# A change to a kernel

A Trainium2 kernel in raw Bass. Each change is traced through the code before it is run; then its result is given, and at the end why.

## The inputs

From the reference program:

~~~python
D_MODEL = 1024
BATCH = 1
SEQ = 512
DEPTH = 1
CHUNK = 64
MIX_WIDTH = D_MODEL
LRU_WIDTH = MIX_WIDTH // 2
ATT_WIDTH = MIX_WIDTH - LRU_WIDTH
LRU_BLOCKS = 8
LRU_BLOCK_W = LRU_WIDTH // LRU_BLOCKS
CONV_W = 4
LRU_C = 8.0
ATT_HEADS = 8
ATT_HEAD_DIM = ATT_WIDTH // ATT_HEADS
Q_BLOCK = 128
D_FF = -(-8 * D_MODEL // (3 * 256)) * 256
IN_COLS = 2 * LRU_WIDTH + 3 * ATT_WIDTH
EPS = 1e-6
GRID_W = 64
HEAD_DIM = 64
NA_HEADS = 8
NA_KH_MAX = 8
NA_KW = 16
NA_QBLK = 16
NA_BAND = 2 * NA_KW
NA_W = NA_HEADS * HEAD_DIM
GQA_HEADS = 8
GQA_KV_HEADS = 2
GQA_QBLK = 128
ROPE_THETA = 10000.0
GQA_Q_W = GQA_HEADS * HEAD_DIM
GQA_KV_W = GQA_KV_HEADS * HEAD_DIM
MEM_TOKENS = 256
MEM_HEADS = 4
MEM_HEAD_DIM = 128
MEM_W = MEM_HEADS * MEM_HEAD_DIM
N_BRANCH = 3
BRANCH_WIDTH = 512
GATE_W = N_BRANCH * D_MODEL
IN_W = 3 * NA_W + GQA_Q_W + 2 * GQA_KV_W + MEM_W + GATE_W
N_EXPERTS = 16
EC_CAPACITY_FACTOR = 2
D_FF_EXPERT = 1024
LN_EPS = 1e-5
RMS_EPS = 1e-6
NEG_INF = -1e30
def setup_inputs(seed=0):
    out = dict(first_inputs(seed))
    for name, value in second_inputs(seed + 1).items():
        if name != "x":
            out[name + "_2"] = value
    return out
def setup_inputs(seed=0):
    import zlib
    import numpy as np
    out = dict(_drawn_inputs(seed))
    spreads = {}
    factors = {'b_rg': 8.0,
     'b_ig': 8.0,
     'b_gate_2': 8.0,
     'na_rpb_2': 28.167,
     'gqa_q_gain_2': 8.0,
     'gqa_k_gain_2': 8.0,
     'ln2_b_2': 2.751}
    for name, (base, spread) in spreads.items():
        noise = np.random.default_rng([zlib.crc32(name.encode()), seed]).standard_normal(out[name].shape)
        drawn = base * np.exp(spread * noise) if base else spread * noise
        out[name] = __import__('jax').numpy.asarray(drawn.astype(out[name].dtype))
    for name, factor in factors.items():
        out[name] = (out[name] * factor).astype(out[name].dtype)
    return out
~~~

## The kernel

This version passes the check below. Parts that the changes do not touch are left out, as marked.

~~~python
from contextlib import ExitStack
import numpy as np
import concourse.bass as bass
from concourse import mybir
P = 128
S = 512
D = 1024
KT = D // P
TT = S // P
UC = 256
DFF = 2816
E = 16
# ... lines 13 to 16 left out
RS = 8
# ... lines 18 to 25 left out
C_ID, C_LT, C_NEG, C_NAM, C_ONE, C_TC = 0, 128, 256, 384, 480, 608
C_EPS6, C_EPS5, C_COS, C_SIN, C_IOTA = 612, 613, 614, 742, 870
C_N1 = C_IOTA
C_N = C_IOTA + S
V_GMIX, V_GFFN, V_CW, V_CB, V_BRG, V_BIG, V_LAM, V_GLRU, V_GATT, V_BG, V_GQ = 0, 8, 16, 32, 36, 40, 44, 48, 52, 56, 80
V_N = 80 + 128
class Step:
    def __init__(self, kind, counts, after=None, kw=None, dst=None, src=None,
                 u=None, w=None, c0=0, K=KT, mode=None, evac=None, nt=S, row0=0, who=(), r0=0,
                 dh=None, dl=None, nf=0, T=TT, k0=0, cols=UC, scale=None, perm=False, f32=False, const=1.0, n0=0,
                 d=0, grow=None, rows=None,
                 att=None, h=0, half=0, n=0, hs=(), qt=(), nkt=(), a=None):
        self.kind, self.counts, self.after, self.kw, self.dst, self.src = kind, counts, after, kw, dst, src
        self.u, self.w, self.c0, self.K, self.mode, self.evac = u, w, c0, K, mode, evac
        self.nt, self.row0, self.who, self.r0 = nt, row0, who, r0
        self.dh, self.dl, self.nf, self.T, self.scale = dh, dl, nf, T, scale
        self.perm, self.f32, self.const, self.n0 = perm, f32, const, n0
        self.d, self.grow, self.rows = d, grow, rows
# ... lines 44 to 48 left out
    at = {}
    for st in plan:
        st.at = dict(at)
        for s, n in st.counts.items():
            at[s] = at.get(s, 0) + n
        st.end = dict(at)
    return at
def build(nc, x, w_in, w_out, w_ffn_in, w_ffn_out, mem, w_in2, w_memkv, w_branch, w_out2, w_router,
# ... lines 57 to 59 left out
    def at(name, kb, shape, dt=F32):
        return nc.alloc_sbuf_tensor_at(name, shape, dt, offset=base + int(kb * 1024), align_bytes=32)
    def sem(name):
        return ctx.enter_context(nc.semaphore(name))
    XH = at("XH", 0, [P, KT, S], F32R)
    XL = at("XL", 16, [P, KT, S], F32R)
# ... lines 66 to 71 left out
    XN = at("XN", 64, [P, TT, D])
# ... lines 73 to 93 left out
    RAW = at("RAW", R0, [P, 2, KT * UC])
# ... lines 95 to 99 left out
    YT = at("YT", R0 + 40, [P, TT, 512])
# ... lines 101 to 112 left out
    LNC = at("LNC", 180.9375, [P, 2, KT])
    GT = at("GT", 72, [P, 2, 2, S])
    MG = at("MG", R0 + 48, [P, KT, S])
    X = at("X", 160.5, [P, TT, D])
    B48 = at("B48", 160.5, [P, 8, 8, 48])
    CST = at("CST", 176.5, [P, C_N1])
    VEC = at("VEC", 180, [P, V_N])
    ST = at("ST", 181, [P, 128])
# ... lines 121 to 132 left out
    SS = at("SS", 24, [P, 2, S], F32R)
# ... lines 134 to 137 left out
    YHM = at("YHM", 56, [P, 2, D], F32R)
    YLM = at("YLM", 197.5, [P, 2, D], F32R)
    IOTA = at("IOTA", 205.5, [P, S])
    GCOL = at("GCOL", 180.8125, [P, E])
    ICOL = at("ICOL", 180.875, [P, E])
    LN2R = at("LN2R", 0, [P, 2, D])
# ... lines 144 to 151 left out
    ps = [ctx.enter_context(nc.psum_tensor(f"bank{i}", [P, 512], F32)) for i in range(8)]
    LIN, SB, TR, PV = ps[0:3], ps[3:5], ps[5:7], ps[7]
    TXB = [TR[0], TR[1], SB[0], SB[1]]
    ident = CST[:, C_ID:C_ID + P]
    wr_rows = CST[:, C_NEG:C_NEG + KT * E].rearrange("p (k e) -> p k e", e=E)
    TX8 = [TR[0], TR[1], SB[0], SB[1], LIN[1], LIN[2], LIN[0], TR[0]]
    ones = CST[:, C_ONE:C_ONE + P]
    def vec(c, n=1):
        return VEC[:, c:c + n]
# ... lines 161 to 172 stand in the diff
    rows2_in = sem("rows2_in")
    wr_in = sem("wr_in")
    lnc_in = sem("lnc_in")
    def wait(e, name, values, less=0):
        v = values.get(name, 0) - less
        if v > 0:
            e.wait_ge(s[name], v)
    plan = []
# ... lines 181 to 183 left out
    def add(kind, counts, **kw):
        st = Step(kind, counts, **kw)
        plan.append(st)
        return st
    def unit(w, c0, K, mode, evac, dst=None, src="x", nt=S, row0=0, k0=0, split=False, **kw):
# ... lines 189 to 204 left out
        st = add("unit", counts, u=len(units), w=w, c0=c0, K=K, mode=mode, evac=evac, dst=dst, src=src,
                 nt=nt, row0=row0, who=sh, r0=len(results), k0=k0, cols=512 if mode == "wide" else UC, kw=kw)
        units.append(st)
        take_banks(st)
        st.now = (0,) if split else range(nres)
# ... lines 210 to 223 left out
    def tx(src, dh, dl, nf, T, scale=None, perm=False, f32=False, const=1.0, **kw):
        st = add("tx", dict(tx_ps=nf, tx_hi=nf, tx_lo=0 if f32 else nf), src=src, dh=dh, dl=dl, nf=nf,
                 T=T, scale=scale, perm=perm, f32=f32, const=const, n0=len(txs), kw=kw)
# ... lines 227 to 233 stand in the diff
        mine = []
        narrow.append(True)
        def s_step(i):
            h, half = divmod(i, halves)
            if kind == "stick":
                half = halves - 1 - half
# ... lines 240 to 272 left out
    def memk(j):
        return lambda: unit(w_memkv[0], UC * j, KT, "F", "copy", dst=lambda r: MKT[:, 2 * j + r, :], src="m", nt=M)
    def memv(j):
# ... lines 276 to 282 stand in the diff
            tx(MEMT, MH, ML, KT, 2, landed=(mem_in, 16))
    lxu = plan[-1]
    conv = add("conv", dict(conv=1), after=lxu)
    for j in range(2):
        unit(win, 512 + UC * j, KT, "F", "copy", dst=lambda r, j=j: LG[:, 2 * j + r, :])
# ... lines 288 to 304 left out
        st = add("lnorm", dict(res=1, evA=1, yn=1), after=qkv[1], who=["act"], r0=len(results))
# ... lines 306 to 312 left out
    last = attention("stick", 4, 4, fill, lambda i: qkv[i // 8])
    rms(YT, YT, 512, after=last)
# ... lines 315 to 318 left out
    rms(X, XN, D, after=plan[-1])
    memv(0)()
    tx(XN, XH, XL, KT, TT, scale=V_GFFN, feeds="x")
    for f0, nf in ((0, 8), (8, 8), (16, 6)):
# ... lines 323 to 345 left out
    def whole(part):
        args, kw = part
# ... lines 348 to 376 left out
    tx(GQT, QG, None, 4, TT, f32=True, const=0.125, loose=True)
    tx(KVT, KG, None, 2, TT, f32=True, twice=True, loose=True)
# ... lines 379 to 386 left out
    for f, j in ((branch, 0), (branch, 1), (gate, 2), (branch, 2), (gate, 3), (branch, 3)):
        whole(f(2, j))
        if f is branch and j == 0:
            add("reload", {})
    y_done = (na_last, gl, ml)
    add("msplit", dict(ms_hi=KT, ms_lo=KT), after=plan[-1])
    for k0 in (0, 4):
# ... lines 394 to 400 stand in the diff
    a = d = 0
    for st, r in results:
# ... lines 403 to 407 left out
    for st in txs:
# ... lines 409 to 424 left out
        def link(self, ins):
            ins.then_inc(self.s, 1)
            self.n += 1
            self.e.wait_ge(self.s, self.n)
# ... lines 429 to 496 left out
        return engine.tensor_tensor(kk[:, :, i::2], two[:, 0, 8:10], two[:, 1, 8:10], op)
    def tokens_first(st, f, bank, dst):
        t, g = divmod(f, 2)
        return bank.rearrange("p (f c) -> p f c", c=P), dst[:, 4 * g:4 * g + 4, t * P:t * P + P]
    def layer_norm_act(act, end):
        wait(act, "ms", end)
        nc.scalar.activation(ST[:, 4:8], ST[:, 97:105:2], ACT.Sqrt,
                             bias=CST[:, C_EPS5:C_EPS5 + 1]).then_inc(s["sd"], 1)
    def layer_norm_stats(link, tiles):
        V = nc.vector
        for t in tiles:
            V.bn_stats(ST[:, 48 + 12 * t:54 + 12 * t], X[:, t, 0:512])
            link(V.bn_stats(ST[:, 54 + 12 * t:60 + 12 * t], X[:, t, 512:1024]))
    def layer_norm_dve(dve, link, end, rows_, landed, value):
        V = nc.vector
        layer_norm_stats(link, range(TT))
        layer_norm_moments(dve, end)
        dve.wait_ge(landed, value)
        for t in range(TT):
            link(V.scalar_tensor_tensor(X[:, t, :], X[:, t, :], ST[:, 96 + 2 * t:97 + 2 * t],
                                        rows_[:, 0, :], ALU.subtract, ALU.mult))
            V.scalar_tensor_tensor(X[:, t, :], X[:, t, :], ST[:, 8 + t:9 + t],
                                   rows_[:, 1, :], ALU.mult, ALU.add).then_inc(s["nrm"], 1)
    def layer_norm_moments(dve, end):
        V = nc.vector
        for t in range(TT):
            ins = V.bn_aggr(ST[:, 96 + 2 * t:98 + 2 * t],
                            ST[:, 48 + 12 * t:60 + 12 * t].rearrange("p (i c) -> p i c", i=2))
        ins.then_inc(s["ms"], 1)
        wait(dve, "sd", end)
        V.reciprocal(ST[:, 8:12], ST[:, 4:8]).then_inc(s["rc"], 1)
        wait(dve, "rc", end)
        wait(dve, "ms", end)
    QUADS, CH, NX = E // QE, 24, len(ONCE)
    ring_in = [sem(f"ring_in{i}") for i in range(RS)]
    once_in = {n: sem(f"once_in{n}") for n in ONCE}
    ringed = [n for n in range(NX + RS) if n not in ONCE]
    (used, oht, ssr, gth, xsc, ev_lo, ev, su, hm, tp, hc, yh, yl, sct, acc) = (
        sem(n) for n in "used oht ssr gth xsc ev_lo ev su hm tp hc yh yl sct acc".split())
# ... lines 536 to 541 stand in the diff
    def quads(e, body):
        body(0, True, False)
# ... lines 544 to 553 left out
    def experts_sp(sp):
        wait(sp, "w_lo", total)
        wait(sp, "pv", total)
        def load(p, n, first):
            i, c = divmod(n, CH)
            slot = weight_slot(n, first)
            landed = once_in[n] if place(n, first) is None else ring_in[place(n, first) % RS]
# ... lines 561 to 568 left out
        def body(p, first, last):
            if first:
                for n in ringed:
                    load(p, n, first)
                wait(sp, "res", total)
                for n in ONCE:
                    load(p, n, first)
            for n in range(NX + RS if first else 0, 2 * CH):
# ... lines 577 to 590 stand in the diff
        wait(act, "pv", total)
        act.dma_start(IOTA[:, :], consts[:, C_IOTA:C_IOTA + S]).then_inc(moe_in, 16)
        act.wait_ge(lnc_in, 32)
        for k in range(0, KT, 2):
            act.wait_ge(s["xt_ps"], k + 1)
            A(X2T[:, k, :], TX8[k][:, :], ACT.Identity, scale=LNC[:, 0, k:k + 1],
              bias=LNC[:, 1, k:k + 1]).then_inc(s["xtA"], 1)
        act.wait_ge(s["lgp"], 1)
        A(LGP[:, :], PV[:, :], ACT.Copy).then_inc(s["lgc"], 1)
# ... lines 600 to 606 stand in the diff
                A(YHM[:, e, 512 * h:512 * h + 512], YB[e][h][:, :], ACT.Copy,
                  scale=GCOL[:, bass.ds(x, 1)]).then_inc(yh, 1)
        def body(p, first, last):
            for n in range(2 * CH):
# ... lines 611 to 615 left out
                if n == 0:
                    for d in range(KT):
                        act.wait_ge(gth, 4 * p + d // 2 + 1)
                        A(XS[:, d, :, :], XG[d // 2][:, d % 2 * 256:d % 2 * 256 + 256].rearrange(
                            "p (e c) -> p e c", e=QE), ACT.Identity, scale=LNC[:, 0, d:d + 1],
                          bias=LNC[:, 1, d:d + 1]).then_inc(xsc, 1)
# ... lines 622 to 627 left out
                if c in (9, 17):
# ... lines 629 to 631 left out
                    A(SG[:, :], GUS[:, 0:DFE], ACT.Silu).then_inc(su, 1)
                if c in (11, 19):
                    act.wait_ge(tp, x + c // 8)
                    if first and n == 11:
                        wait(act, "xal", total)
                    A(HT[:, c // 8 - 1, :, :], HB[:, :].rearrange("p (f c) -> p f c", c=CAP),
                      ACT.Copy).then_inc(hc, 1)
                if c == 20:
# ... lines 640 to 648 stand in the diff
            dve.wait_ge(s["xt_ps"], k + 1)
            V.tensor_scalar(X2T[:, k, :], TX8[k][:, :], LNC[:, 0, k:k + 1], LNC[:, 1, k:k + 1], ALU.mult,
                            ALU.add).then_inc(s["xtD"], 1)
        dve.wait_ge(s["lg2"], 1)
        lg = LIN[0][:, 0:TT * E].rearrange("p (t e) -> p t e", e=E)
        link(V.tensor_reduce(ST[:, 0:4], lg, AX, ALU.max))
        V.tensor_tensor(LGT[:, :, :], lg, ST[:, 0:4].unsqueeze(2).to_broadcast([P, TT, E]),
                        ALU.subtract).then_inc(s["lgs"], 1)
# ... lines 657 to 678 left out
        V.tensor_copy(IDX[:, CAP:2 * CAP], IDU[:, :]).then_inc(s["top"], 1)
# ... lines 680 to 688 left out
        V.tensor_copy(IDB[:, 512:1024], TR[1][:, :]).then_inc(s["icc"], 1)
# ... lines 690 to 701 left out
        def accumulate(g, k):
            dve.wait_ge(sct, 8 * g + k + 1)
            xs = X[:, k // 2, 512 * (k % 2):512 * (k % 2) + 512]
            V.tensor_tensor(xs, TR[k % 2][:, :], xs, ALU.add).then_inc(acc, 1)
        def body(p, first, last):
            for n in range(2 * CH):
# ... lines 708 to 724 left out
                if c == 12:
                    if first and i == 0:
                        wait(dve, "xal", total)
                    else:
                        dve.wait_ge(sct, 8 * (2 * p + i))
# ... lines 730 to 732 left out
                    ins.then_inc(ssr, 1)
                if n == 14 and not last:
                    dve.wait_ge(gth, 4 * p + 4)
                    one_hot_tokens(p + 1)
# ... lines 737 to 759 stand in the diff
            g = slice(32 * (k % 4), 32 * (k % 4) + 32)
            ins = T.matmul(PV[g, :], WR[:, k, :], X2T[:, k, :], start=k < 4, stop=k >= 4)
        ins.then_inc(s["lgp"], 1)
        pe.wait_ge(s["lgc"], 1)
        for t in range(TT):
            ins = T.matmul(LIN[0][:, E * t:E * t + E], LGP[:, t * P:t * P + P], SEL[:, :], start=True, stop=True)
        ins.then_inc(s["lg2"], 1)
        pe.wait_ge(s["af"], 1)
# ... lines 768 to 788 left out
        def scatter(g, k, experts):
            t, c = slice(k // 2 * P, k // 2 * P + P), slice(512 * (k % 2), 512 * (k % 2) + 512)
            if k == 0:
                pe.wait_ge(yh, 2 * experts)
                pe.wait_ge(yl, 2 * experts)
                pe.wait_ge(ssr, g + 1)
            if k >= 2:
                pe.wait_ge(acc, 8 * g + k - 1)
            for e in range(2):
# ... lines 798 to 808 stand in the diff
                else:
                    pe.wait_ge(ring_in[r % RS], 16 * (2 * CH // RS * p + r // RS + 1))
# ... lines 811 to 851 left out
            if not last:
                pe.wait_ge(yl, 2 * (QE * p + 3))
                pe.wait_ge(ev, 4 * (QE * p + 4))
                gather(p + 1)
# ... lines 856 to 863 stand in the diff
    def _(sp):
        for t in range(TT):
            sp.dma_start(X[:, t, :], xv[t]).then_inc(x_in[t], 16)
        for st in plan:
            if st.kind == "unit":
                u, K = st.u, st.K
                if u >= 2:
                    sp.wait_ge(s["w_lo"], u - 1)
                dst = RAW[:, u % 2, :K * st.cols].rearrange("p (k c) -> p k c", c=st.cols)
# ... lines 873 to 876 left out
                else:
                    src = st.w[st.row0:st.row0 + K * P, st.c0:st.c0 + st.cols].rearrange("(k p) c -> p k c", p=P)
                    for h in range(2):
                        kk = slice(h * K // 2, (h + 1) * K // 2)
                        sp.dma_start(dst[:, kk, :], src[:, kk, :]).then_inc(raw_in[u % 2], 16)
                if u == 1:
                    sp.dma_start(MEMT[:, :, :], mem[0].rearrange("(t p) d -> p t d", p=P)).then_inc(mem_in, 16)
            elif st is router:
                experts_sp(sp)
    @block.gpsimd
    def _(pool):
# ... lines 888 to 903 stand in the diff
                wait(pool, "evD", st.at)
                pool.dma_start(GFIN[:, :], rows[0].partition_broadcast(P)).then_inc(rows_in, 16)
            elif st.kind == "save":
                wait(pool, "nrm", st.at)
                pool.dma_start(xd, X[:, :, :]).then_inc(s["saved"], 16)
            elif st.kind == "reload":
                wait(pool, "res", st.at)
                pool.dma_start(X[:, :, :], xd).then_inc(xre_in, 16)
# ... lines 912 to 916 left out
            elif st is ln1:
                wait(pool, "res", st.at)
                for i in range(2):
                    pool.dma_start(LNR[:, i, :], rows[1 + i].partition_broadcast(P)).then_inc(rows_in, 16)
            elif st is router:
                for t in range(TT):
                    pool.wait_ge(s["x2h"], t + 1)
                    nc.gpsimd.tensor_tensor(X2L[:, t, :], X[:, t, :], X2H[:, t, :].bitcast(F32),
                                            ALU.subtract).then_inc(s["x2l"], 1)
                pool.wait_ge(rows_in, 48)
                pool_chain.link(nc.gpsimd.tensor_scalar(LNR[:, :, :], LNR[:, :, :], ALPHA, 1.0, ALU.mult, ALU.mult))
# ... lines 928 to 936 stand in the diff
                pool.wait_ge(win_in, 16 * 16)
                for r in range(8):
                    src = bass.AP(win_rpb.tensor, (7 - r) * 48, [[120 * 48, 16], [15 * 48, 8], [1, 8 * 48]])
                    pool.dma_start(B48[r::8, :, :, :].rearrange("p h r j -> p h (r j)"), src).then_inc(b48_in, 16)
            elif st.kind == "N":
                a, c = st.a, 24 + 2 * (st.a.n % 2)
                pool.wait_ge(s["rcp"], st.end["rcp"])
                for j in range(2):
                    pb = PB[:, a.n % 2, j, :a.nkt[j] * P]
                    ins = nc.gpsimd.tensor_scalar(pb, pb, ST[:, c + j:c + j + 1], 1.0, ALU.mult, ALU.mult)
                ins.then_inc(s["pn"], 1)
    @block.scalar
    def _(act):
        chain = Chain(act, "act_chain")
# ... lines 951 to 958 stand in the diff
                return
            n = units[u].K * units[u].cols
            act.wait_ge(raw_in[u % 2], 32 * (u // 2 + 1))
            if u >= 2:
                act.wait_ge(s["res"], units[u - 1].r0)
            A(WH[:, u % 2, :n], RAW[:, u % 2, :n], ACT.Copy).then_inc(s["w_hi"], 1)
        def evacuate(st, now):
# ... lines 966 to 969 left out
            for r in now.now:
# ... lines 971 to 981 left out
                elif st.evac == "gate":
                    wait(act, "evD", now.at)
                    ins = A(gate_home(st.kw["g"], st.kw["j"])[:, r, :], bank[:, :], ACT.Tanh, scale=0.5,
                            bias=vec(V_BG + 8 * st.kw["g"] + 2 * st.kw["j"] + r))
# ... lines 986 to 1004 left out
        def exponentials(a):
# ... lines 1006 to 1009 left out
            for j in range(2):
# ... lines 1011 to 1014 left out
                A(PB[:, n % 2, j, :nk], src, ACT.Exp, bias=ST[:, 16 + c:17 + c],
                  accum_out=ST[:, 20 + c:21 + c]).then_inc(s["p"], 1)
        for st in plan:
            k = st.kind
            if k == "unit":
                split_hi(st.u + 1)
                evacuate(st, st)
            elif k == "rest":
                evacuate(st.a, st)
            elif k == "tx":
# ... lines 1025 to 1054 stand in the diff
                        act.wait_ge(s["gmm"], 2 * c + w + 1)
                        A(dst[:, c, :], (SB, TR)[c % 2][w][:, :], ACT.Sigmoid,
                          bias=vec((V_BRG, V_BIG)[w] + c)).then_inc(s["sig"], 1)
            elif k == "ldecay":
                link(A(ST[:, 32:36], vec(V_LAM, 4), ACT.Abs))
# ... lines 1060 to 1117 left out
            elif k == "msplit":
                wait(act, "evD", st.at)
                wait(act, "res", st.at)
                for f in range(KT):
                    A(XH[:, f, :], MG[:, f, :], ACT.Copy, scale=0.5).then_inc(s["ms_hi"], 1)
        experts_act(act, chain)
    @block.vector
    def _(dve):
# ... lines 1126 to 1132 stand in the diff
            n = units[u].K * units[u].cols
            dve.wait_ge(s["w_hi"], u + 1)
            V.tensor_tensor(WL[:, u % 2, :n], RAW[:, u % 2, :n], WH[:, u % 2, :n].bitcast(F32),
                            ALU.subtract).then_inc(s["w_lo"], 1)
        def evacuate(st, now):
            for r in now.now:
# ... lines 1139 to 1143 left out
                if st.evac in ("accX", "mixX"):
                    xs = X[:, r, st.c0:st.c0 + st.cols]
                if st.evac == "ffn":
# ... lines 1147 to 1150 left out
                    dve.wait_ge(s["act_hi"], st.end["act_hi"])
                    V.tensor_tensor(AL[:, f, :], FP[:, f % 2, :], AH[:, f, :].bitcast(F32),
                                    ALU.subtract).then_inc(s["act_lo"], 1)
                elif st.evac == "accX":
                    dve.wait_ge(s["evD"], st.at["evD"])
                    V.tensor_tensor(xs, shaped(st, bank), xs, ALU.add).then_inc(s["evD"], 1)
# ... lines 1157 to 1162 stand in the diff
                elif st.evac == "branch":
                    dve.wait_ge(s["evA"], now.at["evA"])
                    m, g = MG[:, 2 * st.kw["j"] + r, :], gate_home(st.kw["g"], st.kw["j"])[:, r, :]
                    if st.kw["g"] == 0:
                        V.scalar_tensor_tensor(m, g, 1.0, bank[:, :], ALU.add, ALU.mult).then_inc(s["evD"], 1)
                    else:
                        link(V.scalar_tensor_tensor(g, g, 1.0, bank[:, :], ALU.add, ALU.mult))
# ... lines 1170 to 1175 stand in the diff
            back = slice(S - 1, None if nk == S else S - 1 - nk, -1)
            if n == 0:
                V.memset(MSK[:, 0:S - P], 0.0)
                V.tensor_scalar(MSK[:, S - P:], CST[:, C_LT:C_LT + P], -1.0, 1.0, ALU.mult, ALU.add)
# ... lines 1180 to 1261 left out
        for st in plan:
# ... lines 1263 to 1269 left out
                reciprocals(st)
            elif k == "tx" and not st.f32:
# ... lines 1272 to 1277 stand in the diff
                        src, lo = tokens_first(st, f, bank, st.dl)
                        hi = hi.bitcast(F32)
                    if st.scale is None:
                        ins = V.tensor_tensor(lo, src, hi, ALU.subtract)
# ... lines 1282 to 1287 stand in the diff
                wait(dve, "rc", st.end)
                if st.grow is not None:
                    dve.wait_ge(rows_in, 16)
                for t in range(TT):
                    r = ST[:, 8 + t:9 + t]
                    if st.grow is None:
                        ins = V.tensor_scalar(st.dst[:, t, :], st.src[:, t, :], r, None, ALU.mult)
                    else:
# ... lines 1296 to 1309 stand in the diff
                V.tensor_copy(WR[:, :, 0:E], wr_rows).then_inc(s["wrp"], 1)
                dve.wait_ge(lnc_in, 32)
            elif k == "conv":
                wait(dve, "evA", st.after.end)
                wait(dve, "evD", st.after.end)
# ... lines 1315 to 1370 left out
            elif k == "msplit":
                for f in range(KT):
                    wait(dve, "ms_hi", st.at, -f - 1)
                    V.scalar_tensor_tensor(XL[:, f, :], MG[:, f, :], 0.5, XH[:, f, :].bitcast(F32),
                                           ALU.mult, ALU.subtract).then_inc(s["ms_lo"], 1)
        experts_dve(dve, chain)
# ... lines 1377 to 1383 stand in the diff
            pe.wait_ge(s["w_lo"], st.u + 1)
            if st.src == "a":
                wait(pe, "act_lo", st.at)
            wait(pe, "ylo", st.at)
            if st.evac == "branch":
                wait(pe, "o", y_done[st.kw["g"]].end)
# ... lines 1390 to 1470 left out
        for st in plan:
# ... lines 1472 to 1474 left out
            elif k == "rest":
                product(st.a, st)
# ... lines 1477 to 1482 stand in the diff
                wait(pe, "rope_p", st.at)
                banks_idle(st)
                wait(pe, "p", st.at)
                wait(pe, "e_ab", st.at)
                for f in range(st.nf):
# ... lines 1488 to 1543 left out
            elif k == "O":
# ... lines 1545 to 1550 left out
                for kt in range(a.nkt[0] if a.att != "stick" else 0):
                    first, last = kt == 0, kt == a.nkt[0] - 1
# ... lines 1553 to 1582 left out
    for at, f in ((C_COS, np.cos), (C_SIN, np.sin)):
# ... lines 1584 to 1586 left out
def kernel(**inputs):
# ... lines 1588 to 1593 left out
    vecs = np.concatenate(
# ... lines 1595 to 1606 left out
    args = {k: nc.dram_tensor(k, v.shape, F32, kind="ExternalInput").ap() for k, v in arrays.items()}
    args["out"] = nc.dram_tensor("out", (1, S, D), F32, kind="ExternalOutput").ap()
    build(nc, **args)
    return _run(nc, [arrays], core_ids=[0]).results[0]["out"]
~~~

## The check

Each version is built for the chip and then run in the instruction-level simulator with its race detector on. The run must end, and the outputs must be finite and agree with the reference within bounds. A version can fail by a data race, a semaphore race, a deadlock, NaN or inf, wrong values, a read of memory that it has not written, or a refusal by the build. The simulator fills memory that was never written with NaN and refuses most reads of bytes that still belong to an earlier tile.

## Change 1, to the kernel above

~~~diff
--- before.py
+++ after.py
@@ -161,12 +161,12 @@
     raw_in = [sem(f"raw_in{i}") for i in range(2)]
     names = """w_hi w_lo res evA evD act_hi act_lo tx_ps tx_hi tx_lo ms sd rc nrm conv gmm sig
                lexp lgl lt lm2 lsq lin lrec ysq yn yhi ylo qk mx e_ab msk p tr ptA ptD pv o rope rxn rope_p
-               ms_hi ms_lo saved band0 band1 x2h x2l xal lgp lgs afp af top ixp icc rcp pn ohi t1 wrp xt_ps xtA xtD lgc lg2""".split()
+               ms_hi ms_lo saved band0 band1 x2h x2l xal lgp lgs afp af top ixp icc rcp pn ohi t1A t1D wrp xt_ps xtA xtD lgc lg2 fms fsd fnr ftn fnrm""".split()
     names.extend(["rms_q", "rsd_q"])
     s = {n: sem(n) for n in names}
     x_in = [sem(f"x_in{t}") for t in range(TT)]
-    consts_in, mem_in, rows_in, b48_in, xre_in, out_in, bd_in, bd0, moe_in = (
-        sem(n) for n in "consts_in mem_in rows_in b48_in xre_in out_in bd_in bd0 moe_in".split())
+    consts_in, vec_in, mem_in, rows_in, b48_in, xre_in, out_in, bd_in, bd0, moe_in = (
+        sem(n) for n in "consts_in vec_in mem_in rows_in b48_in xre_in out_in bd_in bd0 moe_in".split())
     xd = nc.dram_tensor("x_saved", (S, D), F32, kind="Internal").ap().rearrange("(t p) d -> p t d", p=P)
     win_rpb = nc.dram_tensor("win_rpb", (16, 120, 48), F32, kind="Internal").ap()
     win_in = sem("win_in")
@@ -227,7 +227,8 @@
         txs.extend([st] * nf)
         return st
     def rms(src, dst, d, grow=None, **kw):
-        return add("rms", dict(sd=1, rc=1, nrm=TT), src=src, dst=dst, d=d, grow=grow, kw=kw)
+        steps = TT if "ready" in kw else 1
+        return add("rms", dict(sd=steps, rc=steps, nrm=TT), src=src, dst=dst, d=d, grow=grow, kw=kw)
     atts = []
     def attention(kind, heads, halves, fill, after):
         n = heads * halves
@@ -276,7 +277,7 @@
         return lambda: unit(w_memkv[0], 512 + UC * j, KT, "T", "copy", dst=lambda r: MV[:, :, UC * j:UC * j + UC],
                             src="m", nt=M)
     rms(X, XN, D, ready=x_in)
-    tx(XN, XH, XL, KT, TT, scale=V_GMIX, feeds="x")
+    tx(XN, XH, XL, KT, TT, scale=V_GMIX, feeds="x", by_token=True)
     for j in range(2):
         unit(win, UC * j, KT, "F", "copy", dst=lambda r, j=j: LX[:, 2 * j + r, 3:])
         if j == 0:
@@ -394,7 +395,7 @@
         for j in range(2):
             unit(w_out2[0], 512 * j, 4, "wide", "accX" if k0 else "mixX", k0=k0, row0=P * k0)
     last_mix = plan[-1]
-    ln1 = add("ln", dict(ms=1, sd=1, rc=1, t1=TT), after=plan[-1])
+    ln1 = add("ln", dict(ms=TT, sd=TT, rc=TT, t1A=TT - 1, t1D=1), after=plan[-1])
     router = add("router", dict(xt_ps=KT, xtA=KT // 2, xtD=KT // 2, lgp=1, xal=TT))
     total = number(plan)
     res_shares = []
@@ -536,6 +537,7 @@
     GU = [LIN[0], LIN[1], LIN[2], PV]
     XG = [SB[0], SB[1], GU[2], GU[3]]
     YB = [SB, TR]
+    FB = [LIN[0:2], [LIN[2], PV], SB, TR]
     HB = TR[0]
     gu_v = w_gu[0].rearrange("e (k p) f -> p (e k) f", p=P)
     dn_v = w_down[0].rearrange("e (i k p) d -> p (e i) k d", k=2, p=P)
@@ -577,14 +579,19 @@
                 sp.wait_ge(used, ringed[n - NX - RS] + 1 if first and n < NX + 2 * RS else 2 * CH * p + n - RS + 1)
                 load(p, n, first)
         quads(sp, body)
-        for t in range(TT):
-            sp.wait_ge(s["nrm"], total["nrm"] + t + 1)
+        for done, n, t in ((s["fnr"], 1, 0), (s["fnrm"], 1, 2), (s["fnr"], 2, 1), (s["fnrm"], 2, 3)):
+            sp.wait_ge(done, n)
             sp.dma_start(out[0].rearrange("(t p) d -> t p d", p=P)[t], X[:, t, :]).then_inc(out_in, 16)
         sp.wait_ge(out_in, 16 * TT)
-    def experts_pool(pool):
+    def experts_pool(pool, link):
         pool.wait_ge(gth, 4 * QUADS)
         for i in range(2):
             pool.dma_start(LN2R[:, i, :], rows[3 + i].partition_broadcast(P)).then_inc(rows2_in, 16)
+        pool.wait_ge(rows2_in, 32)
+        for t in (0, 1):
+            pool.wait_ge(s["ftn"], 2 * t + 2)
+            link(nc.gpsimd.tensor_tensor(X[:, t, :], X[:, t, :], LN2R[:, 0, :], ALU.mult))
+            nc.gpsimd.tensor_tensor(X[:, t, :], X[:, t, :], LN2R[:, 1, :], ALU.add).then_inc(s["fnr"], 1)
     def experts_act(act, chain):
         A = nc.scalar.activation
         act.preload_act_table_set("exp_and_others")
@@ -600,7 +607,10 @@
         act.wait_ge(s["lgs"], 1)
         A(LGT[:, :, :], LGT[:, :, :], ACT.Exp).then_inc(s["afp"], 1)
         for t in range(TT):
-            act.wait_ge(s["t1"], t + 1)
+            if t == 0:
+                act.wait_ge(s["t1A"], TT - 1)
+            if t == TT - 1:
+                act.wait_ge(s["t1D"], 1)
             A(X2H[:, t, :], X[:, t, :], ACT.Copy).then_inc(s["x2h"], 1)
         def outputs(x, e):
             for h in range(2):
@@ -640,9 +650,25 @@
                     act.wait_ge(used, C)
                     outputs(x, 0)
         quads(act, body)
+        act.preload_act_table_set("sqrt_and_others")
         act.wait_ge(used, 2 * CH * QUADS)
         outputs(E - 1, 1)
-        layer_norm_act(act, {k: v + 1 for k, v in total.items()})
+        def root(t):
+            act.wait_ge(s["fms"], t + 1)
+            A(ST[:, 4 + t:5 + t], ST[:, 97 + 2 * t:98 + 2 * t], ACT.Sqrt,
+              bias=CST[:, C_EPS5:C_EPS5 + 1]).then_inc(s["fsd"], 1)
+        def normalised(t):
+            act.wait_ge(s["rc"], total["rc"] + t + 1)
+            for h in range(2):
+                xs = X[:, t, 512 * h:512 * h + 512]
+                A(xs, xs if t == 1 else FB[t][h][:, :], ACT.Identity, scale=ST[:, 8 + t:9 + t],
+                  bias=ST[:, 12 + t:13 + t]).then_inc(s["ftn"], 1)
+        root(0)
+        root(1)
+        normalised(0)
+        normalised(1)
+        root(2)
+        root(3)
     def experts_dve(dve, chain):
         V, link = nc.vector, chain.link
         for k in range(1, KT, 2):
@@ -737,23 +763,71 @@
         dve.wait_ge(moe_in, 16)
         quads(dve, body)
         outputs(E - 1, 1)
-        for k in range(2 * TT):
-            accumulate(E // 2 - 1, k)
-        dve.wait_ge(acc, 8 * (E // 2))
-        layer_norm_dve(dve, link, {k: v + 1 for k, v in total.items()}, LN2R, rows2_in, 32)
+        def moments(t):
+            for h in range(2):
+                k, src = 2 * t + h, FB[t][h][:, :]
+                if t == 1:
+                    dve.wait_ge(sct, 8 * (E // 2 - 1) + k + 1)
+                    xs = X[:, t, 512 * h:512 * h + 512]
+                    link(V.tensor_tensor(xs, src, xs, ALU.add))
+                    src = xs
+                else:
+                    dve.wait_ge(sct, 8 * (E // 2 - 1) + k + 1)
+                ins = V.bn_stats(ST[:, 48 + 12 * t + 6 * h:54 + 12 * t + 6 * h], src)
+            link(ins)
+            V.bn_aggr(ST[:, 96 + 2 * t:98 + 2 * t],
+                      ST[:, 48 + 12 * t:60 + 12 * t].rearrange("p (i c) -> p i c", i=2)).then_inc(s["fms"], 1)
+        def inverse(t):
+            dve.wait_ge(s["fsd"], t + 1)
+            ins = V.reciprocal(ST[:, 8 + t:9 + t], ST[:, 4 + t:5 + t])
+            if t >= 2:
+                link(ins)
+                return
+            link(ins)
+            V.tensor_scalar(ST[:, 12 + t:13 + t], ST[:, 96 + 2 * t:97 + 2 * t], ST[:, 8 + t:9 + t], -1.0,
+                            ALU.mult, ALU.mult).then_inc(s["rc"], 1)
+        def centred(t):
+            dve.wait_ge(s["fms"], t + 1)
+            for h in range(2):
+                c = slice(512 * h, 512 * h + 512)
+                ins = V.scalar_tensor_tensor(X[:, t, c], FB[t][h][:, :], ST[:, 96 + 2 * t:97 + 2 * t], LN2R[:, 0, c],
+                                             ALU.subtract, ALU.mult)
+            link(ins)
+        def scaled(t):
+            V.scalar_tensor_tensor(X[:, t, :], X[:, t, :], ST[:, 8 + t:9 + t], LN2R[:, 1, :],
+                                   ALU.mult, ALU.add).then_inc(s["fnrm"], 1)
+        moments(0)
+        moments(1)
+        inverse(0)
+        inverse(1)
+        moments(2)
+        dve.wait_ge(rows2_in, 32)
+        centred(2)
+        inverse(2)
+        moments(3)
+        scaled(2)
+        centred(3)
+        inverse(3)
+        scaled(3)
     def experts_pe(pe):
         T = nc.tensor
         for name in ("o", "evA", "evD", "p", "ptA", "ptD", "tx_hi", "tx_lo"):
             wait(pe, name, total)
+        def transposed(k, t):
+            return T.transpose(TX8[k][:, t * P:t * P + P], X[:, t, k * P:k * P + P], ident)
         def features_made(k):
             pe.wait_ge(s["xtD" if k % 2 else "xtA"], k // 2 + 1)
-        pe.wait_ge(s["t1"], TT)
-        for k in range(KT):
-            if k == KT - 1:
-                features_made(0)
-            for t in range(TT):
-                ins = T.transpose(TX8[k][:, t * P:t * P + P], X[:, t, k * P:k * P + P], ident)
-            ins.then_inc(s["xt_ps"], 1)
+        for t in range(TT - 1):
+            pe.wait_ge(s["t1A"], t + 1)
+            for k in range(KT - 1):
+                transposed(k, t)
+        pe.wait_ge(s["t1D"], 1)
+        for k in range(KT - 1):
+            transposed(k, TT - 1).then_inc(s["xt_ps"], 1)
+        features_made(0)
+        for t in range(TT):
+            ins = transposed(KT - 1, t)
+        ins.then_inc(s["xt_ps"], 1)
         pe.wait_ge(s["wrp"], 1)
         for k in range(KT):
             features_made(k)
@@ -798,11 +872,25 @@
                 T.matmul(TR[k % 2][:, :], SS[:, e, t], YHM[:, e, c], start=e == 0, stop=False)
                 ins = T.matmul(TR[k % 2][:, :], SS[:, e, t], YLM[:, e, c], start=False, stop=e == 1)
             ins.then_inc(sct, 1)
+        def residual(t, halves=(0, 1)):
+            for h in halves:
+                T.matmul(FB[t][h][:, :], ident, X[:, t, 512 * h:512 * h + 512], start=True, stop=False)
+        def last_scatter(t, h):
+            for e in range(2):
+                c = slice(512 * h, 512 * h + 512)
+                T.matmul(FB[t][h][:, :], SS[:, e, t * P:t * P + P], YHM[:, e, c],
+                         start=t == 1 and e == 0, stop=False)
+                ins = T.matmul(FB[t][h][:, :], SS[:, e, t * P:t * P + P], YLM[:, e, c], start=False, stop=e == 1)
+            ins.then_inc(sct, 1)
         def body(p, first, last):
             for n in range(2 * CH):
                 i, c = divmod(n, CH)
                 C, x, g = 2 * CH * p + n, QE * p + 2 * i, 2 * p + i
                 slot = weight_slot(n, first)
+                if last and i and c in (18, 20):
+                    pe.wait_ge(ev, 4 * E)
+                    pe.wait_ge(acc, 8 * (E // 2 - 1))
+                    residual(0, (c // 2 - 9,))
                 r = place(n, first)
                 if r is None:
                     pe.wait_ge(once_in[n], 16)
@@ -856,8 +944,16 @@
         gather(0)
         pe.wait_ge(s["icc"], 1)
         quads(pe, body)
+        pe.wait_ge(yl, 2 * (E - 1))
+        residual(2)
+        pe.wait_ge(ssr, E // 2)
         for k in range(2 * TT):
-            scatter(E // 2 - 1, k, E)
+            if k < 2:
+                pe.wait_ge(yh, 2 * E - 1 + k)
+                pe.wait_ge(yl, 2 * E - 1 + k)
+            if k == 4:
+                residual(3)
+            last_scatter(k // 2, k % 2)
     block = ctx.enter_context(nc.Block())
     xv = x[0].rearrange("(t p) d -> t p d", p=P)
     @block.sync
@@ -888,16 +984,18 @@
         pool_chain = Chain(pool, "pool_chain")
         pool.memset(BD[:, :, :, :], 0.0).then_inc(bd0, 1)
         pool.wait_ge(bd0, 1)
+        pool.wait_ge(raw_in[0], 32)
         for w, wd in enumerate((w_rg, w_ig)):
             for q in range(2):
                 pool.dma_start(BD[q * 64:q * 64 + 64, w, :, q * 64:q * 64 + 64],
                                wd[0].rearrange("(c q) i o -> q i c o", q=2)[q]).then_inc(bd_in, 16)
+        pool.wait_ge(bd_in, 64)
         for q in range(16):
             pool.dma_start(win_rpb[q], bass.AP(rpb.tensor, rpb.offset + 15 - q, [[31, 120], [1, 48]])).then_inc(win_in, 16)
         for i in range(2):
             with nc.allow_non_contiguous_dma(reason="a column per partition"):
                 pool.dma_start(LNC[:, i, :], rows[1 + i].rearrange("(k p) -> p k", p=P)).then_inc(lnc_in, 16)
-        pool.wait_ge(consts_in, 32)
+        pool.wait_ge(consts_in, 16)
         pool.dma_start(wr_rows, w_router[0].rearrange("(k p) e -> p k e", p=P)).then_inc(wr_in, 16)
         for st in plan:
             if st is fin:
@@ -928,9 +1026,11 @@
                 pool.wait_ge(s["xt_ps"], KT)
                 pool.wait_ge(s["x2l"], TT)
                 for t in range(TT):
+                    if t == 1:
+                        pool.wait_ge(s["icc"], 1)
                     pool_chain.link(nc.gpsimd.tensor_tensor(X[:, t, :], X[:, t, :], LNR[:, 0, :], ALU.mult))
                     nc.gpsimd.tensor_tensor(X[:, t, :], X[:, t, :], LNR[:, 1, :], ALU.add).then_inc(s["xal"], 1)
-                experts_pool(pool)
+                experts_pool(pool, pool_chain.link)
             elif st is txx:
                 wait(pool, "saved", st.at)
                 wait(pool, "tx_lo", st.end)
@@ -951,8 +1051,8 @@
         link = chain.link
         A = nc.scalar.activation
         act.dma_start(CST[:, :], consts[:, 0:C_N1]).then_inc(consts_in, 16)
-        act.dma_start(VEC[:, :], vecs).then_inc(consts_in, 16)
-        act.wait_ge(consts_in, 32)
+        act.dma_start(VEC[:, :], vecs).then_inc(vec_in, 16)
+        act.preload_act_table_set("sqrt_and_others")
         eps6, eps5, one = CST[:, C_EPS6:C_EPS6 + 1], CST[:, C_EPS5:C_EPS5 + 1], CST[:, C_ONE:C_ONE + 1]
         def split_hi(u):
             if u >= len(units):
@@ -1025,30 +1125,44 @@
                 for f in range(st.nf):
                     act.wait_ge(s["tx_ps"], st.n0 + f + 1)
                     src, dst = TXB[(st.n0 + f) % 4][:, :st.T * P], st.dh[:, f, :]
+                    if "by_token" in st.kw:
+                        src = ps[f][:, :]
                     if "norm" in st.kw:
                         src, dst = tokens_first(st, f, src, st.dh)
                     scale = st.const if st.scale is None else vec(st.scale + f)
                     A(dst, src, ACT.Copy, scale=scale).then_inc(s["tx_hi"], 1)
+            elif k == "rms" and "ready" in st.kw:
+                for t in range(TT):
+                    act.wait_ge(st.kw["ready"][t], 16)
+                    link(A(XN[:, t, :], st.src[:, t, :], ACT.Square, accum_out=ST[:, t:t + 1]))
+                    if t == 0:
+                        act.wait_ge(consts_in, 16)
+                    A(ST[:, 4 + t:5 + t], ST[:, t:t + 1], ACT.Sqrt, scale=1.0 / st.d, bias=eps6).then_inc(s["sd"], 1)
+                split_hi(0)
+                act.wait_ge(vec_in, 16)
             elif k == "rms":
                 for t in range(TT):
-                    if "ready" in st.kw:
-                        act.wait_ge(st.kw["ready"][t], 16)
-                    elif st.src is YT:
+                    if st.src is YT:
                         wait(act, "o", st.at)
                     else:
                         wait(act, "evD", st.at, TT - 1 - t)
                     if st.dst is YT:
                         dump = PB[:, t // 2, t % 2, :]
                     else:
-                        dump = (XN[:, t, :] if t == TT - 1 or "ready" in st.kw else
+                        dump = (XN[:, t, :] if t == TT - 1 else
                                 (PB[:, t, :, :] if t < 2 else PT[:, :, :]).rearrange("p a b -> p (a b)"))
                     ins = A(dump, st.src[:, t, :], ACT.Square, accum_out=ST[:, t:t + 1])
                 link(ins)
                 A(ST[:, 4:8], ST[:, 0:4], ACT.Sqrt, scale=1.0 / st.d, bias=eps6).then_inc(s["sd"], 1)
-                if "ready" in st.kw:
-                    split_hi(0)
             elif k == "ln":
-                layer_norm_act(act, st.end)
+                for t in range(TT):
+                    act.wait_ge(s["ms"], st.at.get("ms", 0) + t + 1)
+                    A(ST[:, 4 + t:5 + t], ST[:, 97 + 2 * t:98 + 2 * t], ACT.Sqrt,
+                      bias=CST[:, C_EPS5:C_EPS5 + 1]).then_inc(s["sd"], 1)
+                    if t < TT - 1:
+                        act.wait_ge(s["rc"], st.at.get("rc", 0) + t + 1)
+                        A(X[:, t, :], X[:, t, :], ACT.Identity, scale=ST[:, 8 + t:9 + t],
+                          bias=ST[:, 12 + t:13 + t]).then_inc(s["t1A"], 1)
             elif k == "lgate":
                 for c in range(4):
                     for w, dst in enumerate((LR, LI)):
@@ -1126,7 +1240,6 @@
         chain = Chain(dve, "dve_chain")
         link = chain.link
         V = nc.vector
-        dve.wait_ge(consts_in, 32)
         def split_lo(u):
             if u >= len(units):
                 return
@@ -1157,6 +1270,10 @@
                     if st is last_mix:
                         dve.wait_ge(s["evD"], res_shares[n][1])
                         layer_norm_stats(link, (r,))
+                        V.bn_aggr(ST[:, 96 + 2 * r:98 + 2 * r], ST[:, 48 + 12 * r:60 + 12 * r].rearrange(
+                            "p (i c) -> p i c", i=2)).then_inc(s["ms"], 1)
+                        if r:
+                            deviation(r - 1)
                 elif st.evac == "mixX":
                     dve.wait_ge(xre_in, 16)
                     V.scalar_tensor_tensor(xs, xs, ALPHA, shaped(st, bank), ALU.mult, ALU.add).then_inc(s["evD"], 1)
@@ -1170,6 +1287,11 @@
                         V.tensor_tensor(m, m, g, ALU.add).then_inc(s["evD"], 1)
                 else:
                     V.tensor_copy(st.dst(r), shaped(st, bank)).then_inc(s["evD"], 1)
+        def deviation(t):
+            dve.wait_ge(s["sd"], ln1.at.get("sd", 0) + t + 1)
+            link(V.reciprocal(ST[:, 8 + t:9 + t], ST[:, 4 + t:5 + t]))
+            V.tensor_scalar(ST[:, 12 + t:13 + t], ST[:, 96 + 2 * t:97 + 2 * t], ST[:, 8 + t:9 + t], -1.0,
+                            ALU.mult, ALU.mult).then_inc(s["rc"], 1)
         def weights(a):
             n, v = a.n, [0, 0]
             nk = a.nkt[0] * P
@@ -1272,6 +1394,8 @@
                 for f in range(st.nf):
                     dve.wait_ge(s["tx_hi"], tx_free[st.n0 + f][0])
                     src, hi, lo = TXB[(st.n0 + f) % 4][:, :st.T * P], st.dh[:, f, :].bitcast(F32), st.dl[:, f, :]
+                    if "by_token" in st.kw:
+                        src = ps[f][:, :]
                     if "norm" in st.kw:
                         bank = src
                         src, hi = tokens_first(st, f, bank, st.dh)
@@ -1282,6 +1406,15 @@
                     else:
                         ins = V.scalar_tensor_tensor(lo, src, vec(st.scale + f), hi, ALU.mult, ALU.subtract)
                     ins.then_inc(s["tx_lo"], 1)
+            elif k == "rms" and "ready" in st.kw:
+                for t in range(TT):
+                    dve.wait_ge(s["sd"], t + 1)
+                    V.reciprocal(ST[:, 8 + t:9 + t], ST[:, 4 + t:5 + t]).then_inc(s["rc"], 1)
+                    dve.wait_ge(s["rc"], t + 1)
+                    V.tensor_scalar(XN[:, t, :], X[:, t, :], ST[:, 8 + t:9 + t], None, ALU.mult).then_inc(s["nrm"], 1)
+                split_lo(0)
+                dve.wait_ge(consts_in, 16)
+                dve.wait_ge(vec_in, 16)
             elif k == "rms":
                 wait(dve, "sd", st.end)
                 V.reciprocal(ST[:, 8:12], ST[:, 4:8]).then_inc(s["rc"], 1)
@@ -1296,14 +1429,12 @@
                         ins = V.scalar_tensor_tensor(st.dst[:, t, :], st.src[:, t, :], r, st.grow[:, :],
                                                      ALU.mult, ALU.mult)
                     ins.then_inc(s["nrm"], 1)
-                if "ready" in st.kw:
-                    split_lo(0)
             elif k == "ln":
                 wait(dve, "evD", st.at)
-                layer_norm_moments(dve, st.end)
-                for t in range(TT):
-                    V.tensor_scalar(X[:, t, :], X[:, t, :], ST[:, 96 + 2 * t:97 + 2 * t], ST[:, 8 + t:9 + t],
-                                    ALU.subtract, ALU.mult).then_inc(s["t1"], 1)
+                dve.wait_ge(s["sd"], st.end["sd"])
+                link(V.reciprocal(ST[:, 11:12], ST[:, 7:8]))
+                V.tensor_scalar(X[:, TT - 1, :], X[:, TT - 1, :], ST[:, 102:103], ST[:, 11:12],
+                                ALU.subtract, ALU.mult).then_inc(s["t1D"], 1)
                 dve.wait_ge(wr_in, 16)
                 V.tensor_reduce(SEL[:, :], ident.rearrange("p (g e) -> p e g", g=4)[:, 0:E, :], AX, ALU.add)
                 V.memset(WR[:, :, E:], 0.0)
@@ -1377,7 +1508,7 @@
     @block.tensor
     def _(pe):
         T = nc.tensor
-        pe.wait_ge(consts_in, 32)
+        pe.wait_ge(consts_in, 16)
         def product(st, now):
             XHs, XLs = SRC[st.src]
             wh, wl = (w[:, st.u % 2, :st.K * st.cols].rearrange("p (k c) -> p k c", c=st.cols) for w in (WH, WL))
@@ -1477,6 +1608,14 @@
             elif k == "tx":
                 if "landed" in st.kw:
                     pe.wait_ge(*st.kw["landed"])
+                for t in range(TT if "by_token" in st.kw else 0):
+                    pe.wait_ge(s["nrm"], t + 1)
+                    for f in range(st.nf):
+                        ins = T.transpose(ps[f][:, t * P:t * P + P], st.src[:, t, f * P:f * P + P], ident)
+                        if t == TT - 1:
+                            ins.then_inc(s["tx_ps"], 1)
+                if "by_token" in st.kw:
+                    continue
                 for name in () if "loose" in st.kw else ("o",) if "norm" in st.kw else ("nrm", "o"):
                     wait(pe, name, st.at)
                 wait(pe, "rope", st.at)
~~~

### Trace

1. Inventory of the hunks, in order.
   - Names: `t1` becomes `t1A`/`t1D`; `fms fsd fnr ftn fnrm` and `vec_in` are new.
   - `rms` counts: `sd` and `rc` become TT for the `ready` call.
   - First `tx` gets `by_token=True`, so banks `ps[0..7]` hold the transposes.
   - `ln1` counts: `ms=TT, sd=TT, rc=TT, t1A=TT - 1, t1D=1`.
   - `FB` groups eight banks by token.
   - SP output waits move to `fnr`/`fnrm`; Pool does the last scale and shift for tokens 0 and 1.
   - ACT: x2h waits on `t1A`/`t1D`; the final norm becomes `root`/`normalised`.
   - DVE: the final norm becomes `moments`, `inverse`, `centred`, `scaled`.
   - PE: router transposes go token by token; the last scatter accumulates onto `residual` in `FB`.
   - Pool start: waits on `raw_in[0]` and `bd_in`; `consts_in` 32 becomes 16; a wait on `icc` before token 1.
   - ACT/DVE first rms per token; `ln` per token; DVE `deviation` inside `last_mix`.
   - PE start wait is 16; PE `by_token` transposes.

2. Start-up. Is any CST or VEC read early? ACT's Sqrt at t=0 is behind `act.wait_ge(consts_in, 16)`. VEC is first needed as `scale=vec(...)` in the `tx`, behind `act.wait_ge(vec_in, 16)`. DVE waits for both before leaving the rms step. PE needs `ident`, behind 16. Each semaphore now counts one DMA, so 16 means that everything has landed.

3. Pool start. `pool.wait_ge(raw_in[0], 32)`: SP issues unit 0's two halves with no preceding wait, giving 32. Unit 2's further increments need `w_lo` 1, which follows the read of RAW slot 0. `bd_in` 64 is four DMAs of 16. Neither wait can stick.

4. First rms. At t=0: Square into XN[:,0], linked; Sqrt raises `sd` to 1. DVE waits `sd` 1, takes the reciprocal, `rc` 1, waits for it, writes XN[:,0], `nrm` 1. At t=3, `sd`, `rc` and `nrm` all reach 4. The declared `steps = TT` matches four increments. PE waits `nrm` t+1 before transposing.

5. `by_token` banks. At t=3 each f raises `tx_ps`; ACT reads `ps[f]` only after `n0+f+1`, while PE is on another bank. DVE then reads after `tx_hi`. The next unit writes LIN banks, and its matmuls take XH/XL. Its exact waits on `tx_lo` are in left-out lines of `product`, so this stays undecided and carries no finding.

6. `ln1` on `last_mix`. The wide unit yields r = 0..3, one per token (`X[:, r, ...]`). With base values ms0, sd0, rc0:
   - r=0: stats, `bn_aggr`, `ms` = ms0+1, no `deviation`.
   - r=1: `ms` = ms0+2, then `deviation(0)` waits `sd` sd0+1, which ACT gives from `ms` ms0+1; `rc` = rc0+1.
   - r=2: `deviation(1)`, `rc` = rc0+2.
   - r=3: `deviation(2)`, `rc` = rc0+3.
   ACT's Identity for t = 0, 1, 2 waits `rc` up to rc0+3, so `t1A` reaches 3. ACT does not wait on `rc` at t=3. No hang here.

7. Token 3. DVE's `ln` step waits `sd` sd0+4, then `link(V.reciprocal(ST[:, 11:12], ST[:, 7:8]))` and a `tensor_scalar` that increments `t1D`. `link` increments the chain semaphore, not `rc`. So `ln1` performs three `rc` increments while its counts say `rc=TT`, which is four. Does anyone depend on the declared figure?

8. `total = number(plan)` sums the declared counts, so `total["rc"]` includes 4 for `ln1`. Writing R for `total["rc"]`, the real value when the experts begin is R−1. The other contributors balance: the ready rms gives 4 for 4, and the other rms steps increment once for their 1. `deviation` is a new name called only in `last_mix`, so no left-out line can call it for token 3.

9. The final norm uses R. ACT: `act.wait_ge(s["rc"], total["rc"] + t + 1)`.
   - DVE `inverse(0)` raises `rc` from R−1 to R.
   - DVE `inverse(1)` raises it to R+1.
   - `inverse(2)` and `inverse(3)` return at `if t >= 2` without an increment.
   - ACT `normalised(0)` waits R+1: it passes, one step late.
   - ACT `normalised(1)` waits R+2: the highest value ever reached is R+1.
   Nothing after that raises `rc`, so ACT stops for good.

10. Consequences. `root(2)` stands behind `normalised(1)` on ACT, so `fsd` stays at 2. DVE's `inverse(2)` waits `fsd` 3 and stops. `ftn` stays at 2, so Pool finishes t=0 and waits for `ftn` 4 at t=1. SP gets `fnr` 1, stores token 0, then waits for `fnrm` 1, which `scaled(2)` after `inverse(2)` would have given. Four queues are stuck on every schedule.

11. Can an earlier fault be met first? Router transposes begin at `t1A` 1 while DVE may still evacuate r=2 and r=3. But `experts_pe` first runs `wait(pe, name, total)` with `evD` among the names, so all banks of `last_mix` have been read. The rewrite of TR[0] at k=7 is behind `features_made(0)`. SP, Pool and ACT read X after `t1A`/`t1D`: ACT waits `t1A` 3 before the first X2H copy and `t1D` before token 3.

12. Pool's wait on `icc` before token 1: `icc` comes from DVE's index work, and the printed DVE waits on `xal` come later, at c=12 of the expert loop. No cycle shows in the printed lines.

13. Final banks. `residual(0)` enters LIN[0] and LIN[1] at c = 18 and 20 after `ev` 4·E, and `acc` 8·(E/2−1) settles X. `residual(2)` uses LIN[2] and PV; `residual(3)` uses TR after the k=2,3 scatters. Tokens 0, 2 and 3 start from `start=True` in `residual`, token 1 from its own start flag. DVE's `moments` wait on `sct` per k. The Trainium skill's PSUM page says that a matmul without the first flag adds where the written-bit is set, which is what follows the residual here.

14. Weighing. The undecided bank reuse after the first `tx` is only possible; the `rc` shortfall is certain and independent of timing. Declared 4 against performed 3 leaves `normalised(1)` waiting for R+2 with R+1 as the ceiling. The forecast is a hang in the closing layer norm.

Verdict before the run: it deadlocks (chance of passing: 4 in 100).

### Result

The version deadlocked.

~~~text
DeadlockException: Deadlock detected!
simulate(): machine quiescent with 12 timeline(s) still parked — deadlock:
  The program has branches, so an instruction said to be still to come may never run.
  Core 0: ACT is stuck at I-3041 (Activation, kernel.py:664): rc (Sem114) is 12 and must be >= 13. Everything found on this core that adds to it has run; DVE I-5540 (TensorScalarPtr, kernel.py:787) is the last in program order.
  Core 0: SP is stuck at I-1098 (DMACopy, kernel.py:584): fnrm (Sem173) is 0 and must be >= 1. DVE I-5561 (TensorScalarPtr, kernel.py:797) would add 1, but comes 5 instructions after I-5553, where DVE is stuck; 1 more instruction would add to it.
  Core 0: PL is stuck at I-1333 (TensorTensor, kernel.py:593): ftn (Sem172) is 2 and must be >= 4. ACT I-3041 (Activation, kernel.py:664) would add 1, but ACT is stuck at it; 1 mo
~~~

## Trying a fix

Steps 7 to 9 found this. ACT's `rc` is 12 and must reach 13, so `total["rc"]` is 11 while 10 were performed. The declaration must count `deviation`'s three increments; token 3 needs none. The printed `ms`, `sd`, `t1A` and `t1D` counts balance.

~~~diff
--- before.py
+++ after.py
@@ -396,5 +396,5 @@
             unit(w_out2[0], 512 * j, 4, "wide", "accX" if k0 else "mixX", k0=k0, row0=P * k0)
     last_mix = plan[-1]
-    ln1 = add("ln", dict(ms=TT, sd=TT, rc=TT, t1A=TT - 1, t1D=1), after=plan[-1])
+    ln1 = add("ln", dict(ms=TT, sd=TT, rc=TT - 1, t1A=TT - 1, t1D=1), after=plan[-1])
     router = add("router", dict(xt_ps=KT, xtA=KT // 2, xtD=KT // 2, lgp=1, xal=TT))
     total = number(plan)
~~~

With `total["rc"]` at 10, `normalised(0)` waits for 11 and `normalised(1)` for 12, which `inverse(0)` and `inverse(1)` supply. Then `root(2)` and `root(3)` run, and `fnr` and `fnrm` both reach 2. The waits inside `ln1` start from `st.at` and do not move. The remaining risk is the closing code for tokens 1 to 3, which the hang kept from finishing; its printed semaphores and bank uses look ordered, so a pass is likely. Chance of passing: 88 in 100.

The patched version passed the check.

The pass confirms the count: the closing norm runs to its end, all four stores are made, and the check finds no race there. The patched version was not run on a chip. The patch cures the fault by making the declaration true. It adds no order, gives up no overlap and keeps every other part of the change. One sentence above needs correcting: DVE's wait on `sd` in the `ln` step is computed from `st.end["sd"]`, not from `st.at`. The patch leaves the count of `sd` alone, so that wait does not move either.

## Why change 1 failed

The rule comes from the code: `number(plan)` sums declared counts, so a wait computed from its totals stands for the intended increment only if the declared counts of that semaphore add up to the increments issued. Where a total is too high and no further increment makes up the difference, the last such wait cannot be met. Before the change, `layer_norm_moments` raised `rc` once for the norm, which agreed with `rc=1`. A chip would hang too (not run): the Trainium skill's page on hangs lists unsatisfiable semaphore waits as a cause.

The trace in hindsight. The forecast was right. Steps 7 to 9 decided it, and step 10's stuck queues match the message. One false step, 13: "`residual(2)` uses LIN[2] and PV". `FB` is `[LIN[0:2], [LIN[2], PV], SB, TR]`, so `residual(2)` uses SB, and LIN[2] and PV belong to token 1; this does not touch the finding. Step 5 left bank reuse open because of left-out lines. The patched version keeps that code, so the check found no race there; nothing is settled for a chip. Step 8's balance of the other `rc` steps rested partly on left-out plan lines; the message's values for `rc` and the pass confirm it.

To carry over. When a change alters how often a step raises a semaphore, as when it splits one signal into per-token increments, count the increments really issued and compare them with the count declared for the plan, since later waits are computed from those totals.
